# A change to a kernel

A Trainium2 kernel in Tile for eight cores. Each change is traced through the code before it is run; then its result is given, and at the end why.

## The inputs

From the reference program:

~~~python
D_MODEL = 2048
BATCH = 1
SEQ = 512
DEPTH = 1
HEAD_DIM = 64
A_HEADS = 8
A_WIDTH = A_HEADS * HEAD_DIM
DILATED_PAIRS = ((128, 1), (512, 4), (2048, 16))
B_WIDTH = 512
CONV_WIDTH = 31
C_Q_HEADS = 16
C_KV_HEADS = 2
C_WIDTH = C_Q_HEADS * HEAD_DIM
C_WINDOW = 128
MIX_WIDTH = A_WIDTH + B_WIDTH + C_WIDTH
IN_WIDTHS = (A_WIDTH, A_WIDTH, A_WIDTH,
             B_WIDTH, B_WIDTH,
             C_WIDTH, C_KV_HEADS * HEAD_DIM, C_KV_HEADS * HEAD_DIM)
IN_WIDTH = sum(IN_WIDTHS)
D_FF = -(-(8 * D_MODEL) // (3 * 256)) * 256
BLOCK = 128
EPS = 1e-6
kernel_name = "hybrid_dilated_conformer_swa_sink_block"
_drawn_inputs = setup_float32
def setup_float32(seed: int = 0) -> dict:
    key = jax.random.key(0)
    ks = jax.random.split(key, 17)
    f32 = jnp.float32
    nrm = lambda k, shp: jax.random.normal(k, shp, dtype=f32)
    return {
        "x": nrm(ks[0], (BATCH, SEQ, D_MODEL)),
        "norm1_g": 1.0 + 0.02 * nrm(ks[1], (DEPTH, D_MODEL)),
        "w_in": nrm(ks[2], (DEPTH, D_MODEL, IN_WIDTH)) * D_MODEL ** -0.5,
        "a_q_g": 1.0 + 0.02 * nrm(ks[3], (DEPTH, HEAD_DIM)),
        "a_k_g": 1.0 + 0.02 * nrm(ks[4], (DEPTH, HEAD_DIM)),
        "conv_w": nrm(ks[5], (DEPTH, CONV_WIDTH, B_WIDTH)) * CONV_WIDTH ** -0.5,
        "conv_b": 0.02 * nrm(ks[6], (DEPTH, B_WIDTH)),
        "conv_ln_g": 1.0 + 0.02 * nrm(ks[7], (DEPTH, B_WIDTH)),
        "conv_ln_b": 0.02 * nrm(ks[8], (DEPTH, B_WIDTH)),
        "c_q_g": 1.0 + 0.02 * nrm(ks[9], (DEPTH, HEAD_DIM)),
        "c_k_g": 1.0 + 0.02 * nrm(ks[10], (DEPTH, HEAD_DIM)),
        "c_sinks": 0.5 * nrm(ks[11], (DEPTH, C_Q_HEADS)),
        "w_out": nrm(ks[12], (DEPTH, MIX_WIDTH, D_MODEL)) * MIX_WIDTH ** -0.5,
        "norm2_g": 1.0 + 0.02 * nrm(ks[13], (DEPTH, D_MODEL)),
        "w_gate": nrm(ks[14], (DEPTH, D_MODEL, D_FF)) * D_MODEL ** -0.5,
        "w_up": nrm(ks[15], (DEPTH, D_MODEL, D_FF)) * D_MODEL ** -0.5,
        "w_down": nrm(ks[16], (DEPTH, D_FF, D_MODEL)) * D_FF ** -0.5,
    }
def setup_float32(seed=0):
    import zlib
    import numpy as np
    out = dict(_drawn_inputs(seed))
    spreads = {}
    factors = {'norm1_g': 6.191,
     'a_q_g': 8.0,
     'a_k_g': 8.0,
     'conv_b': 17.287,
     'conv_ln_g': 35.366,
     'conv_ln_b': 36.42,
     'c_q_g': 8.0,
     'c_k_g': 8.0,
     'c_sinks': 200.0,
     'norm2_g': 12.438}
    for name, (base, spread) in spreads.items():
        noise = np.random.default_rng([zlib.crc32(name.encode()), seed]).standard_normal(out[name].shape)
        drawn = base * np.exp(spread * noise) if base else spread * noise
        out[name] = __import__('jax').numpy.asarray(drawn.astype(out[name].dtype))
    for name, factor in factors.items():
        out[name] = (out[name] * factor).astype(out[name].dtype)
    return out
def setup_inputs():
    return {k: jnp.asarray(v).astype(jnp.bfloat16) for k, v in setup_float32(0).items()}
~~~

## The kernel

This version passes the check below. Lines that stand in the diff are not repeated here, as marked.

~~~python
import contextlib
import numpy as np
import ml_dtypes
import concourse.bass as bass
from concourse import mybir
BF = mybir.dt.bfloat16
F32 = mybir.dt.float32
FR = mybir.dt.float32r
A = mybir.AluOpType
AF = mybir.ActivationFunctionType
AX = mybir.AxisListType
EPS = 1e-6
NEG = -1e30
GROUP = [list(range(8))]
ALL = ("core_a", "core_b", "hbm")
def input_shard_spec():
    return {
        "conv_w": (None, None, ALL),
        "conv_b": (None, ALL),
        "conv_ln_g": (None, ALL),
        "conv_ln_b": (None, ALL),
        "c_sinks": (None, ALL),
        "w_out": (None, None, ALL),
        "norm2_g": (None, ALL),
        "w_gate": (None, None, ALL),
        "w_up": (None, None, ALL),
        "w_down": (None, None, ALL),
    }
def _tables():
    i = np.arange(128)[:, None]
    j = np.arange(128)[None, :]
    ident = (i == j).astype(np.float32)
    ident2 = (i % 64 == np.arange(64)[None, :]).astype(np.float32)
    blk = (i // 64 == j // 64).astype(np.float32) / 64.0
    def mult(dist):
        m = ((dist >= 0) & (dist <= 128)).astype(np.float32)
        m += ((dist >= 0) & (dist % 4 == 0))
        m += ((dist >= 0) & (dist % 16 == 0))
        return m
    mC = [np.where((128 * d + i - j >= 0) & (128 * d + i - j <= 127), 0.0, NEG) for d in (1, 0)]
    ms = [mult(128 * d + i - j) for d in (3, 2, 1, 0)]
    ln = [np.where(m > 0, np.log(np.maximum(m, 1)), NEG).astype(np.float32) for m in ms]
    hi = [m.astype(ml_dtypes.bfloat16).astype(np.float32) for m in ln]
    lo = [np.where(m > 0, a - b, 0.0) for m, a, b in zip(ms, ln, hi)]
    t1 = np.concatenate([ident, ident2, blk], 1)
    t2 = np.concatenate(mC + hi + lo, 1)
    return t1.astype(ml_dtypes.bfloat16), t2.astype(ml_dtypes.bfloat16)
def kernel(tc, ins, outs):
    nc = tc.nc
    V, S, G, T = nc.vector, nc.scalar, nc.gpsimd, nc.tensor
    out = outs[0]
    t1np, t2np = _tables()
    t1d = nc.inline_tensor(t1np, name="tab1")
    t2d = nc.inline_tensor(t2np, name="tab2")
    dep_info = mybir.DependencyInfo(mybir.DependencyClass.Sync, mybir.DependencyReason.DATA)
    def after(a, b):
        tc.add_manual_dep(a.ins, b.ins.name, dep_info)
    cst = tc.sbuf_pool(name="cst", bufs=1)
# ... lines 59 to 73 stand in the diff
        ones = cp.tile([128, 128], BF, name="ones")
        onesf = cp.tile([128, 128], F32, name="onesf")
        g1 = cp.tile([128, 16], F32, name="g1")
        vec = cp.tile([128, 8], F32, name="vec")
        ckg = cp.tile([128, 64], BF, name="ckg")
        sink = cp.tile([128, 2], BF, name="sink")
        wo = mp.tile([128, 2, 8, 256], BF, name="wo")
        wgu = mp.tile([128, 16, 1408], BF, name="wgu")
        xs = mp.tile([128, 4, 256], BF, name="xs")
        mixAB = mp.tile([128, 512], BF, name="mixAB")
        mixC = mp.tile([128, 512], BF, name="mixC")
        gAB = mp.tile([128, 8, 512], BF, name="gAB")
        gC = mp.tile([128, 8, 512], BF, name="gC")
        x1 = mp.tile([128, 2, 512], BF, name="x1")
        x1g = [mp.tile([128, 2, 256], BF, name=f"x1g{h}") for h in range(2)]
        gX = [mp.tile([128, 8, 512], BF, name=f"gX{h}") for h in range(2)]
        st1 = mp.tile([1, 1024], F32, name="st1")
        gst1 = mp.tile([8, 1024], F32, name="gst1")
        st2 = [mp.tile([1, 256], F32, name=f"st2{h}") for h in range(2)]
        gst2 = [mp.tile([8, 256], F32, name=f"gst2{h}") for h in range(2)]
        RB = mp.tile([128, 512], F32, name="RB")
        coll = tc.collective(
            replica_groups=GROUP,
# ... lines 97 to 103 stand in the diff
                sem_i[0] += 1
                inc = cc.remote_dma_broadcast_einops(dst, src, remote_sem=s, repeat=pattern)
                cc.wait_inc(s, inc, acquire=[dst])
            hT = ep.tile([128, 16, 512], BF, name="hT")
            w = ep.tile([128, 16, 576], BF, name="w")
            t2 = ep.tile([128, 1280], BF, name="t2")
            mskC, mskH, mskL = t2[:, 0:256], t2[:, 256:768], t2[:, 768:1280]
            g1s = ep.tile([16, 128], BF, name="g1s")
            stg = ep.tile([32, 128], BF, name="stg")
            cw = ep.tile([32, 64], BF, name="cw")
            w2 = ep.tile([128, 16], F32, name="w2")
# ... lines 115 to 120 stand in the diff
            dgR = ep.tile([128, 4, 128], F32, name="dgR")
            dgE = ep.tile([128, 4, 128], BF, name="dgE")
            RSB = ep.tile([128, 512], F32, name="RSB")
            qA = ep.tile([64, 512], FR, name="qA")
            kA = ep.tile([64, 512], FR, name="kA")
            qC = ep.tile([64, 2, 512], FR, name="qC")
            kC = ep.tile([64, 512], FR, name="kC")
            vA = ep.tile([128, 4, 64], BF, name="vA")
            vC = ep.tile([128, 4, 64], BF, name="vC")
# ... lines 130 to 139 stand in the diff
            pid = nc.sync.partition_id()
            kv = nc.sync.snap(pid // 4)
            xv = ins["x"][0]
            xr = xv.rearrange("(r p) c -> p r c", p=128)
# ... lines 144 to 162 stand in the diff
            nc.sync.dma_start(out=t2[:], in_=t2d[:, :])
            load_w(448, pid * 64, 64)
            load_w(512, 512 + pid * 64, 64)
            nc.sync.dma_start(out=xs[:], in_=xr[:, :, bass.ds(pid * 256, 256)])
            wov = ins["w_out"][0]
            nc.sync.dma_start(out=wo[:, 1, :, :], in_=wov[1024:2048, :].rearrange("(r p) c -> p r c", p=128))
            nc.sync.dma_start(out=wo[0:64, 0, :, :], in_=wov[0:512, :].rearrange("(r p) c -> p r c", p=64))
            nc.sync.dma_start(out=wo[64:128, 0, :, :], in_=wov[512:1024, :].rearrange("(r p) c -> p r c", p=64))
            wgv = ins["w_gate"][0].rearrange("(k p) c -> p k c", p=128)
            wuv = ins["w_up"][0].rearrange("(k p) c -> p k c", p=128)
            for kc in range(2):
                k8 = slice(kc * 8, kc * 8 + 8)
                nc.sync.dma_start(out=wgu[:, k8, 0:256], in_=wgv[:, k8, 0:256])
                nc.sync.dma_start(out=wgu[:, k8, 768:1024], in_=wuv[:, k8, 0:256])
            gu2 = []
            for kc in range(4):
                k4 = slice(kc * 4, kc * 4 + 4)
                gu2.append(nc.sync.dma_start(out=wgu[:, k4, 256:704], in_=wgv[:, k4, 256:704]))
                gu2.append(nc.sync.dma_start(out=wgu[:, k4, 1024:1408], in_=wuv[:, k4, 256:640]))
            gu2.append(nc.sync.dma_start(out=wgu[:, :, 704:768], in_=wuv[:, :, 640:704]))
            pace = [0]
            def paced(inst):
                if pace[0] < len(gu2):
                    after(gu2[pace[0]], inst)
                    pace[0] += 1
            S.preload_act_table_set(LNEXP)
# ... lines 189 to 194 stand in the diff
                    pb = bankb()
                    for i in range(2):
                        k = c * 4 + j * 2 + i
                        for rb in range(4):
                            T.transpose(pb[:, i * 512 + rb * 128:i * 512 + (rb + 1) * 128], x[:, rb, k * 128:(k + 1) * 128], ident)
                    for i in range(2):
                        k = c * 4 + j * 2 + i
                        if i == 0:
# ... lines 203 to 243 stand in the diff
            skf = cp.tile([128, 2], F32, name="skf")
# ... lines 245 to 258 stand in the diff
                r = wa.tile([128, 512], F32, name="qr")
# ... lines 260 to 285 stand in the diff
                S.activation(kh, kh, AF.Exp, scale=-0.5)
# ... lines 287 to 367 stand in the diff
            var = wa.tile([64, 512], F32, name="var", bufs=1)
# ... lines 369 to 421 stand in the diff
                V.tensor_copy(st2[hf][:], sps[0:1, 0:256])
                bcast(gst2[hf][:], st2[hf][:], "R p f -> S (R p) f")
        with tc.sbuf_pool(name="late", bufs=1, reuse_waits="tile") as lp:
            gA = [[lp.tile([128, 8, 256], BF, name=f"gA{h}{i}") for i in range(5)] for h in range(2)]
            gL = [lp.tile([128, 4, 256], BF, name=f"gL{h}") for h in range(2)]
            gO = [(gAB, gC)[r // 2][:, :, (r % 2) * 256:(r % 2) * 256 + 256] for r in range(4)]
            wd = lp.tile([128, 8, 5, 256], BF, name="wd")
            wdl = lp.tile([128, 4, 256], BF, name="wdl")
            wdv = ins["w_down"][0].rearrange("(r f) c -> r f c", r=8)
            wds = []
            for r in range(8):
                wds.append(nc.sync.dma_start(out=wd[:, r, :, :], in_=wdv[r, 0:640, :].rearrange("(i p) c -> p i c", p=128)))
            wdls = []
            for r in range(8):
                wdls.append(nc.sync.dma_start(out=wdl[r * 16:r * 16 + 16, :, :], in_=wdv[r, 640:704, :].rearrange("(p a) c -> p a c", a=4)))
            coll2 = tc.collective(
                replica_groups=GROUP,
                shared_outs=[t[:] for g in gA for t in g] + [t[:] for t in gL] + [gAB[:], gC[:]],
                sems=16,
            )
            with coll2 as cc:
                sem_i[0] = 0
                def bcast2(dst, src, pattern="R p f -> S p R f", sizes=None):
                    s = cc.sems[sem_i[0]]
                    sem_i[0] += 1
                    inc = cc.remote_dma_broadcast_einops(dst, src, remote_sem=s, repeat=pattern, sizes=sizes)
# ... lines 448 to 460 stand in the diff
                        pg = bank()
                        pgv = pg[:].rearrange("p (t c) -> p t c", t=2)
                        at = wp.tile([128, 256], BF, name="at")
                        if i < 5:
                            for t in range(2):
                                for k in range(16):
                                    T.matmul(pgv[:, t, :], wgu[:, k, t * 768 + i * 128:t * 768 + (i + 1) * 128], gx[:, k, :], start=k == 0, stop=k == 15)
                            gu = wp.tile([128, 2, 256], BF, name="gu")
                            V.tensor_tensor(gu[:], pgv, Rh.unsqueeze(1).to_broadcast([128, 2, 256]), A.mult)
                            sg = wp.tile([128, 256], BF, name="sg")
                            S.activation(sg[:], gu[:, 0, :], AF.Silu)
                            done = V.tensor_tensor(at[:], sg[:], gu[:, 1, :], A.mult)
                            t_ = hf * 6 + i
                            if t_ < 8:
                                after(wds[t_], done)
                                after(wdls[t_], done)
                            bcast2(gA[hf][i][:], at[:])
                        else:
                            for k in range(16):
                                T.matmul(pg[:, 0:256], wgu[:, k, 640:768], gx[:, k, :], start=k == 0, stop=k == 15)
                            gu = wp.tile([64, 2, 256], BF, name="gul")
                            V.tensor_tensor(gu[:, 0, :], pg[0:64, 0:256], Rh[0:64, :], A.mult)
                            V.tensor_tensor(gu[:, 1, :], pg[64:128, 0:256], Rh[64:128, :], A.mult)
                            sg = wp.tile([64, 256], BF, name="sgl")
                            S.activation(sg[:], gu[:, 0, :], AF.Silu)
                            done = V.tensor_tensor(at[0:64, :], sg[:], gu[:, 1, :], A.mult)
                            if hf == 0:
                                after(wds[5], done)
                                after(wdls[5], done)
                            bcast2(gL[hf][:], at[0:64, :],
                                   "R (q a) f -> S (R q) a f", {"a": 4})
                for rb in range(4):
                    hf, r0 = rb // 2, (rb % 2) * 128
                    pd = bank()
                    n = 0
                    for i in range(5):
                        for r_ in range(8):
                            T.matmul(pd[:, 0:256], gA[hf][i][:, r_, r0:r0 + 128], wd[:, r_, i, :], start=n == 0, stop=False)
                            n += 1
                    for m in range(2):
                        T.matmul(pd[:, m * 128:(m + 1) * 128], x1[:, m, rb * 128:(rb + 1) * 128], ident, start=False, stop=False)
                    for a in range(4):
                        T.matmul(pd[:, 0:256], gL[hf][:, a, r0:r0 + 128], wdl[:, a, :], start=False, stop=a == 3)
                    ob = wp.tile([128, 256], BF, name="ob")
                    V.tensor_copy(ob[:], pd[:, 0:256])
                    bcast2(gO[rb], ob[:])
                    nc.sync.dma_start(out=out[0, rb * 128:(rb + 1) * 128, :].rearrange("p (r c) -> p r c", r=8), in_=gO[rb])
~~~

## The check

Each version is built for the chip and then run in the instruction-level simulator with its race detector on. The run must end, and the outputs must be finite and agree with the reference within bounds. A version can fail by a data race, a semaphore race, a deadlock, NaN or inf, wrong values, a read of memory that it has not written, or a refusal by the build. The simulator fills memory that was never written with NaN and refuses most reads of bytes that still belong to an earlier tile. Tile gives a tile its slot at its first write; tiles of one tag take their slots in the order in which the code first writes them, while other ready work may be reordered; a deadlock over slots is found when the kernel is built.

## Change 1, to the kernel above

~~~diff
--- before.py
+++ after.py
@@ -59,15 +59,14 @@
     main = tc.sbuf_pool(name="main", bufs=1)
     wk = tc.sbuf_pool(name="wk", bufs=3)
     stack = contextlib.ExitStack()
-    psp = tc.psum_pool(name="psp", bufs=6)
-    pst = tc.psum_pool(name="pst", bufs=2)
-    with cst as cp, main as mp, wk as wp, psp as pp, pst as pt:
+    psp = tc.psum_pool(name="psp", bufs=8)
+    with cst as cp, main as mp, wk as wp, psp as pp:
         def bank():
             return pp.tile([128, 512], F32, name="bank", tag="bank")
         def bankb():
-            return pt.tile([128, 1024], BF, name="bankb", tag="bankb")
+            return pp.tile([128, 1024], BF, name="bankb", tag="bank")
         LNEXP, SILU = "natural_log_exp_and_others", "silu_and_others"
-        act_order = tc.manual_schedule(engines={mybir.EngineType.Activation})
+        order = tc.manual_schedule(engines={mybir.EngineType.Activation, mybir.EngineType.PE, mybir.EngineType.DVE})
         t1 = cp.tile([128, 320], BF, name="t1")
         ident, ident2, blk = t1[:, 0:128], t1[:, 128:192], t1[:, 192:320]
         identr = cp.tile([128, 128], FR, name="identr")
@@ -97,7 +96,7 @@
             shared_outs=[gAB[:], gC[:], gst1[:], gX[0][:], gX[1][:], gst2[0][:], gst2[1][:]],
             sems=10,
         )
-        with tc.sbuf_pool(name="early", bufs=1) as ep, coll as cc, act_order:
+        with tc.sbuf_pool(name="early", bufs=1) as ep, coll as cc, order:
             sem_i = [0]
             def bcast(dst, src, pattern="R p f -> S p R f"):
                 s = cc.sems[sem_i[0]]
@@ -115,6 +114,7 @@
             Wd = ep.tile([128, 16, 64], BF, name="Wd")
             hp = ep.tile([128, 544], BF, name="hp")
             ss = ep.tile([128, 4], F32, name="ss")
+            ssp = ep.tile([128, 8], F32, name="ssp")
             msx = ep.tile([128, 4], F32, name="msx")
             e2x = ep.tile([128, 4], F32, name="e2x")
             rs = ep.tile([128, 4], F32, name="rs")
@@ -130,10 +130,10 @@
             ckn = ep.tile([128, 4, 64], FR, name="ckn")
             px = stack.enter_context(tc.sbuf_pool(name="px", bufs=1))
             x = px.tile([128, 4, 2048], BF, name="x")
+            S.dma_start(out=t1[:], in_=t1d[:, :])
             S.dma_start(out=g1s[:], in_=ins["norm1_g"][0].rearrange("(k p) -> k p", p=128))
-            S.dma_start(out=t1[:], in_=t1d[:, :])
-            V.memset(stg[:], 0.0)
-            V.memset(cw[:], 0.0)
+            G.memset(stg[:], 0.0)
+            G.memset(cw[:], 0.0)
             V.memset(ones[:], 1.0)
             V.memset(onesf[:], 1.0)
             V.memset(hp[:], 0.0)
@@ -144,19 +144,32 @@
             wi = ins["w_in"][0].rearrange("(k p) c -> p k c", p=128)
             def load_w(c0, off, n, k0=0, k1=16):
                 nc.sync.dma_start(out=w[:, k0:k1, c0:c0 + n], in_=wi[:, k0:k1, bass.ds(off, n)])
-            for c in range(4):
-                nc.sync.dma_start(out=x[:, :, c * 512:c * 512 + 512], in_=xr[:, :, c * 512:c * 512 + 512])
-                if c % 2:
-                    load_w(0, 1536 + pid * 64, 64, c * 4 - 4, c * 4 + 4)
-                    load_w(64, 2048 + pid * 64, 64, c * 4 - 4, c * 4 + 4)
+            def load_x(c0, c1):
+                nc.sync.dma_start(out=x[:, :, c0:c1], in_=xr[:, :, c0:c1])
+            load_x(0, 256)
+            load_x(256, 512)
+            load_x(512, 1024)
+            load_w(0, 1536 + pid * 64, 64, 0, 8)
+            load_w(64, 2048 + pid * 64, 64, 0, 8)
+            load_x(1024, 1536)
+            load_x(1536, 2048)
+            load_w(0, 1536 + pid * 64, 64, 8, 16)
+            load_w(64, 2048 + pid * 64, 64, 8, 16)
             G.dma_start(out=cw[0:31, :], in_=ins["conv_w"][0])
+            G.dma_start(out=sink[:], in_=ins["c_sinks"][0:1, :].to_broadcast([128, 2]))
             G.dma_start(out=stg[0:2, :], in_=ins["norm2_g"][0].rearrange("(k p) -> k p", p=128))
-            for row, c0, nm in ((2, 0, "a_q_g"), (2, 64, "a_k_g"), (3, 0, "c_q_g"), (3, 64, "c_q_g"),
-                                (4, 0, "conv_b"), (5, 0, "conv_ln_g"), (6, 0, "conv_ln_b")):
-                G.dma_start(out=stg[row:row + 1, c0:c0 + 64], in_=ins[nm][0:1, :])
-            G.dma_start(out=ckg[:], in_=ins["c_k_g"][0:1, :].to_broadcast([128, 64]))
-            G.dma_start(out=sink[:], in_=ins["c_sinks"][0:1, :].to_broadcast([128, 2]))
-            load_w(128, 2560 + pid * 128, 128)
+            def small(q, row, c0, nm):
+                q.dma_start(out=stg[row:row + 1, c0:c0 + 64], in_=ins[nm][0:1, :])
+            small(G, 4, 0, "conv_b")
+            small(G, 5, 0, "conv_ln_g")
+            small(G, 6, 0, "conv_ln_b")
+            load_w(128, 2560 + pid * 128, 128, 0, 8)
+            load_w(128, 2560 + pid * 128, 128, 8, 16)
+            small(nc.sync, 3, 0, "c_q_g")
+            small(nc.sync, 3, 64, "c_q_g")
+            small(nc.sync, 2, 0, "a_q_g")
+            small(nc.sync, 2, 64, "a_k_g")
+            nc.sync.dma_start(out=ckg[:], in_=ins["c_k_g"][0:1, :].to_broadcast([128, 64]))
             load_w(256, 1024 + pid * 64, 64)
             load_w(320, 3712 + kv * 64, 64)
             load_w(384, 3584 + kv * 64, 64)
@@ -189,6 +202,8 @@
             pv = bankb()
             T.transpose(pv[:, 0:16], g1s[:, :], ident[0:16, 0:16])
             V.tensor_copy(g1[:], pv[:, 0:16])
+            junk = px.tile([128, 2048], BF, name="junk")
+            junkv = px.tile([128, 512], BF, name="junkv")
             ug = bank()
             for c in range(4):
                 for j in range(2):
@@ -203,41 +218,46 @@
                             V.tensor_scalar(hT[:, k, :], pb[:, 0:512], g1[:, k:k + 1], None, A.mult)
                         else:
                             S.activation(hT[:, k, :], pb[:, 512:1024], AF.Copy, scale=g1[:, k:k + 1])
-                if c % 2:
-                    for k in range(c * 4 - 4, c * 4 + 4):
-                        T.matmul(ug[:], w[:, k, 0:128], hT[:, k, :], start=k == 0, stop=k == 15)
-            junk = px.tile([128, 2048], BF, name="junk")
-            for rb in range(2):
-                S.activation(junk[:], x[:, rb, :], AF.Square, accum_out=ss[:, rb:rb + 1])
-                V.scalar_tensor_tensor(x[:, rb + 2, :], x[:, rb + 2, :], 1.0, x[:, rb + 2, :], A.mult, A.mult, accum_out=ss[:, rb + 2:rb + 3])
+                cs = slice(c * 512, c * 512 + 512)
+                S.activation(junk[:, 0:512], x[:, 2, cs], AF.Square, accum_out=ssp[:, c:c + 1])
+                V.scalar_tensor_tensor(junkv[:], x[:, 3, cs], 1.0, x[:, 3, cs], A.mult, A.mult, accum_out=ssp[:, 4 + c:5 + c])
+                if c == 1:
+                    for k in range(8):
+                        T.matmul(ug[:], w[:, k, 0:128], hT[:, k, :], start=k == 0, stop=False)
+            S.activation(junk[:], x[:, 0, :], AF.Square, accum_out=ss[:, 0:1])
+            V.scalar_tensor_tensor(x[:, 1, :], x[:, 1, :], 1.0, x[:, 1, :], A.mult, A.mult, accum_out=ss[:, 1:2])
+            V.tensor_reduce(ss[:, 2:4], ssp[:].rearrange("p (a b) -> p a b", a=2), AX.X, A.add)
             V.tensor_scalar(msx[:], ss[:], 1.0 / 2048, EPS, A.mult, A.add)
             S.activation(rs[:], msx[:], AF.Ln)
             S.activation(rs[:], rs[:], AF.Exp, scale=-0.5)
             idb = ident.unsqueeze(1).to_broadcast([128, 4, 128])
             V.tensor_tensor(dgR[:], idb, rs[:].unsqueeze(2).to_broadcast([128, 4, 128]), A.mult)
             V.tensor_scalar(e2x[:], msx[:], EPS, None, A.mult)
+            V.tensor_tensor(dgE[:], idb, e2x[:].unsqueeze(2).to_broadcast([128, 4, 128]), A.mult)
+            for k in range(8, 16):
+                T.matmul(ug[:], w[:, k, 0:128], hT[:, k, :], start=False, stop=k == 15)
             rsb = bank()
             T.matmul(rsb[:], onesf[:], dgR[:].rearrange("p a b -> p (a b)"), start=True, stop=True)
             S.copy(RSB[:], rsb[:])
+            pv = bankb()
+            T.transpose(pv[0:64, 32:64], cw[:, :], ident[0:32, 0:32])
+            T.transpose(pv[:, 0:32], stg[:, :], ident[0:32, 0:32])
+            V.tensor_scalar(w2[0:64, :], pv[0:64, 32:64:2], 1.0, None, A.mult)
+            V.tensor_scalar(w2[64:128, :], pv[0:64, 33:64:2], 1.0, None, A.mult)
+            V.tensor_tensor(Wd[:], ident2.unsqueeze(1).to_broadcast([128, 16, 64]),
+                            w2[:].unsqueeze(2).to_broadcast([128, 16, 64]), A.mult)
             stack.close()
             wa = stack.enter_context(tc.sbuf_pool(name="wa", bufs=2, reuse_waits="tile"))
-            S.preload_act_table_set(SILU)
+            def sigmoid(dst, src, tmp):
+                V.tensor_scalar(tmp, src, -80.0, None, A.max)
+                S.activation(tmp, tmp, AF.Exp, scale=-1.0)
+                S.activation(tmp, tmp, AF.Ln, bias=1.0)
+                S.activation(dst, tmp, AF.Exp, scale=-1.0)
             ugs = wa.tile([128, 512], F32, name="ugs", bufs=1)
             V.tensor_tensor(ugs[:], ug[:], RSB[:], A.mult)
-            th = wa.tile([64, 512], BF, name="th", bufs=1)
-            S.activation(th[:], ugs[64:128, :], AF.Tanh, scale=0.5)
-            V.scalar_tensor_tensor(hp[0:64, 30:542], th[:], 1.0, ugs[0:64, :], A.add, A.mult)
-            V.tensor_copy(hp[64:128, 0:543], hp[0:64, 1:544])
-            V.tensor_tensor(dgE[:], idb, e2x[:].unsqueeze(2).to_broadcast([128, 4, 128]), A.mult)
-            S.preload_act_table_set(LNEXP)
-            pv = bankb()
-            T.transpose(pv[:, 0:32], stg[:, :], ident[0:32, 0:32])
+            th = wa.tile([64, 512], F32, name="th", bufs=1)
+            sigmoid(th[:], ugs[64:128, :], th[:])
             V.tensor_copy(vec[:], pv[:, 0:8])
-            T.transpose(pv[0:64, 32:64], cw[:, :], ident[0:32, 0:32])
-            V.tensor_scalar(w2[0:64, :], pv[0:64, 32:64:2], 0.5, None, A.mult)
-            V.tensor_scalar(w2[64:128, :], pv[0:64, 33:64:2], 0.5, None, A.mult)
-            V.tensor_tensor(Wd[:], ident2.unsqueeze(1).to_broadcast([128, 16, 64]),
-                            w2[:].unsqueeze(2).to_broadcast([128, 16, 64]), A.mult)
             qs = cp.tile([128, 2], F32, name="qs")
             V.tensor_scalar(qs[:], vec[:, 2:4], 0.125, None, A.mult)
             V.tensor_copy(identr[:], ident)
@@ -245,14 +265,35 @@
             V.tensor_copy(skf[:], sink[:])
             nsk = cp.tile([128, 2], F32, name="nsk")
             V.tensor_scalar(nsk[:], sink[:], -1.0, None, A.mult)
+            V.tensor_tensor(hp[0:64, 30:542], th[:], ugs[0:64, :], A.mult)
+            V.tensor_copy(hp[64:128, 0:543], hp[0:64, 1:544])
             def proj(c0):
                 ps = bank()
                 for k in range(16):
-                    T.matmul(ps[:], w[:, k, c0:c0 + 128], hT[:, k, :], start=k == 0, stop=k == 15)
-                return ps
-            def norm_stat(ps):
-                sq = wa.tile([128, 512], BF, name="sq")
-                S.activation(sq[:], ps[:], AF.Square)
+                    yield T.matmul(ps[:], w[:, k, c0:c0 + 128], hT[:, k, :], start=k == 0, stop=k == 15)
+                yield ps
+            def conv():
+                yp = bank()
+                for i in range(16):
+                    yield T.matmul(yp[0:64, :], Wd[:, i, :], hp[:, 2 * i:2 * i + 512], start=i == 0, stop=i == 15)
+                yield yp
+            def o_windowed(hf):
+                po = bank()
+                n = 0
+                for m in range(2):
+                    pm = po[:, m * 256:(m + 1) * 256]
+                    for b in range(2):
+                        T.matmul(pm[:, b * 128:(b + 1) * 128], xs[:, hf * 2 + b, m * 128:(m + 1) * 128], ident, start=m + b == 0, stop=False, skip_group_check=True)
+                for m in range(2):
+                    pm = po[:, m * 256:(m + 1) * 256]
+                    for k in range(8):
+                        yield T.matmul(pm, wo[:, 1, k, m * 128:(m + 1) * 128], gC[:, k, hf * 256:hf * 256 + 256], start=False, stop=False, skip_group_check=True)
+                yield po
+            def fill(g, n):
+                for _ in range(n):
+                    r = next(g)
+                return r
+            def norm_stat(sq):
                 mp_ = bank()
                 T.matmul(mp_[:], ones[:], dgE[:].rearrange("p a b -> p (a b)"), start=True, stop=False)
                 T.matmul(mp_[:], blk, sq[:], start=False, stop=True)
@@ -260,26 +301,24 @@
                 S.activation(r[:], mp_[:], AF.Ln)
                 S.activation(r[:], r[:], AF.Exp, scale=-0.5)
                 return r
-            ps = proj(128)
-            r = norm_stat(ps)
-            for h in range(2):
-                hs = slice(h * 64, h * 64 + 64)
-                V.scalar_tensor_tensor(qC[:, h, :], ps[hs, :], qs[hs, 1:2], r[hs, :], A.mult, A.mult)
+            psC = fill(proj(128), 17)
+            sq = wa.tile([128, 512], BF, name="sq")
+            S.activation(sq[:], psC[:], AF.Square)
             kss = ep.tile([128, 4], F32, name="kss")
-            prs = []
-            for h2 in range(2):
-                pr = bank()
-                prv = pr[:, 0:384].rearrange("p (b c) -> p b c", b=2)
-                prs.append(prv)
-                for b in range(2):
-                    rb = h2 * 2 + b
-                    for k in range(16):
-                        T.matmul(prv[:, b, :], hT[:, k, rb * 128:(rb + 1) * 128], w[:, k, 256:448], start=k == 0, stop=k == 15)
+            prs = [None] * 2
+            def vck(rb):
+                if rb % 2 == 0:
+                    pr = bank()
+                    prs[rb // 2] = pr[:, 0:384].rearrange("p (b c) -> p b c", b=2)
+                prv = prs[rb // 2][:, rb % 2, :]
+                for k in range(16):
+                    T.matmul(prv, hT[:, k, rb * 128:(rb + 1) * 128], w[:, k, 256:448], start=k == 0, stop=k == 15)
+            def ck_norm(h2):
+                prv = prs[h2]
                 for b in range(2):
                     rb = h2 * 2 + b
                     ks = wa.tile([128, 64], BF, name="ks")
                     S.activation(ks[:], prv[:, b, 128:192], AF.Square, accum_out=kss[:, rb:rb + 1])
-                    V.tensor_scalar(vC[:, rb, :], prv[:, b, 64:128], rs[:, rb:rb + 1], None, A.mult)
                 kh = kss[:, h2 * 2:h2 * 2 + 2]
                 V.scalar_tensor_tensor(kh, kh, 1.0 / 64, e2x[:, h2 * 2:h2 * 2 + 2], A.mult, A.add)
                 S.activation(kh, kh, AF.Ln)
@@ -287,81 +326,149 @@
                 for b in range(2):
                     rb = h2 * 2 + b
                     V.scalar_tensor_tensor(ckn[:, rb, :], prv[:, b, 128:192], kss[:, rb:rb + 1], ckg[:], A.mult, A.mult)
+            def ck_T(h2):
                 kp = bank()
                 for b in range(2):
                     T.matmul(kp[0:64, b * 128:(b + 1) * 128], ckn[:, h2 * 2 + b, :], identr[:], start=True, stop=True)
                 S.copy(kC[:, h2 * 256:h2 * 256 + 256], kp[0:64, 0:256])
+            def v_copy(h2):
                 for b in range(2):
                     rb = h2 * 2 + b
-                    V.tensor_scalar(vA[:, rb, :], prv[:, b, 0:64], rs[:, rb:rb + 1], None, A.mult)
-            def softmax_T(sp, H, nk, hasmax, tag):
-                nkb = nk // 128
-                spv = sp[:, 0:H * nk].rearrange("p (h c) -> p h c", h=H)
-                negM = wa.tile([128, H], F32, name="negM" + tag)
-                V.tensor_reduce(negM[:], spv, AX.X, A.max, negate=True)
-                if hasmax:
-                    V.tensor_tensor(negM[:], negM[:], nsk[:], A.min)
-                    es = wa.tile([128, H], F32, name="es")
-                    V.tensor_tensor(es[:], negM[:], skf[:], A.add)
-                P = wa.tile([128, H, nk], BF, name="P" + tag, padded_shape=[128, H, 512 // H])
-                den = wa.tile([128, H], F32, name="den" + tag)
-                for h in range(H):
-                    S.activation(P[:, h, :], spv[:, h, :], AF.Exp, bias=negM[:, h:h + 1], accum_out=den[:, h:h + 1])
-                if hasmax:
-                    S.activation(es[:], es[:], AF.Exp)
-                    V.tensor_tensor(den[:], den[:], es[:], A.add)
-                V.reciprocal(den[:], den[:])
-                dg = wa.tile([128, H, 128], BF, name="dg" + tag)
-                V.tensor_tensor(dg[:], ident.unsqueeze(1).to_broadcast([128, H, 128]), den[:].unsqueeze(2).to_broadcast([128, H, 128]), A.mult)
-                tp = bank()
-                for kb in range(nkb):
+                    V.tensor_scalar(vC[:, rb, :], prs[h2][:, b, 64:128], rs[:, rb:rb + 1], None, A.mult)
+                    V.tensor_scalar(vA[:, rb, :], prs[h2][:, b, 0:64], rs[:, rb:rb + 1], None, A.mult)
+            class Unit:
+                def __init__(self, qb, dil):
+                    self.qb, self.dil = qb, dil
+                    self.H = 1 if dil else 2
+                    self.k0 = 0 if dil else max(qb - 1, 0)
+                    self.nk = (qb + 1 - self.k0) * 128
+                def scores(self):
+                    qb, nk, k0 = self.qb, self.nk, self.k0
+                    self.sp = sp = bank()
+                    if self.dil:
+                        T.matmul(sp[:, 0:nk], ident, mskH[:, 512 - nk:512], start=True, stop=False)
+                        T.matmul(sp[:, 0:nk], ident, mskL[:, 512 - nk:512], start=False, stop=False)
+                        T.matmul(sp[:, 0:nk], qA[:, qb * 128:(qb + 1) * 128], kA[:, 0:nk], start=False, stop=True)
+                        return
+                    for h in range(2):
+                        T.matmul(sp[:, h * nk:(h + 1) * nk], ident, mskC[:, 256 - nk:256], start=h == 0, stop=False, skip_group_check=True)
+                    for h in range(2):
+                        T.matmul(sp[:, h * nk:(h + 1) * nk], qC[:, h, qb * 128:(qb + 1) * 128], kC[:, k0 * 128:k0 * 128 + nk],
+                                 start=False, stop=h == 1, skip_group_check=True)
+                def exps(self):
+                    H, nk, tag = self.H, self.nk, "CA"[self.dil]
+                    spv = self.sp[:, 0:H * nk].rearrange("p (h c) -> p h c", h=H)
+                    negM = wa.tile([128, H], F32, name="negM" + tag)
+                    V.tensor_reduce(negM[:], spv, AX.X, A.max, negate=True)
+                    if not self.dil:
+                        V.tensor_tensor(negM[:], negM[:], nsk[:], A.min)
+                        self.es = es = wa.tile([128, H], F32, name="es")
+                        V.tensor_tensor(es[:], negM[:], skf[:], A.add)
+                    self.P = wa.tile([128, H, 512 // H], BF, name="P" + tag)
+                    self.den = wa.tile([128, H], F32, name="den" + tag)
                     for h in range(H):
-                        o = (kb * H + h) * 128
-                        T.matmul(tp[:, o:o + 128], P[:, h, kb * 128:(kb + 1) * 128], dg[:, h, :], start=True, stop=True)
-                pT = wa.tile([128, 512], BF, name="pT" + tag)
-                n = nkb * H * 128
-                return pT, tp, n
-            def attC(qb, op):
-                k0 = max(qb - 1, 0)
-                nk = (qb + 1 - k0) * 128
-                sp = bank()
-                for h in range(2):
-                    T.matmul(sp[:, h * nk:(h + 1) * nk], qC[:, h, qb * 128:(qb + 1) * 128], kC[:, k0 * 128:k0 * 128 + nk],
-                             start=h == 0, stop=False, skip_group_check=True)
-                for h in range(2):
-                    T.matmul(sp[:, h * nk:(h + 1) * nk], ident, mskC[:, 256 - nk:256], start=False, stop=h == 1, skip_group_check=True)
-                pT, tp, n = softmax_T(sp, 2, nk, True, "C")
-                paced(V.tensor_copy(pT[:, 0:n], tp[:, 0:n]))
-                c = (qb % 2) * 256
-                for kb in range(nk // 128):
-                    T.matmul(op[0:64, c:c + 256], vC[:, k0 + kb, :], pT[:, kb * 256:kb * 256 + 256], start=kb == 0, stop=kb == nk // 128 - 1)
-            for hf in range(2):
-                op = bank()
-                for u in range(2):
-                    attC(hf * 2 + u, op)
+                        S.activation(self.P[:, h, 0:nk], spv[:, h, :], AF.Exp, bias=negM[:, h:h + 1], accum_out=self.den[:, h:h + 1])
+                    if not self.dil:
+                        S.activation(es[:], es[:], AF.Exp)
+                def diag(self):
+                    H, den = self.H, self.den
+                    if not self.dil:
+                        V.tensor_tensor(den[:], den[:], self.es[:], A.add)
+                    V.reciprocal(den[:], den[:])
+                    self.dg = wa.tile([128, H, 128], BF, name="dg" + "CA"[self.dil])
+                    for h in range(H):
+                        V.tensor_scalar(self.dg[:, h, :], ident, den[:, h:h + 1], None, A.mult)
+                def turn(self):
+                    H, nkb = self.H, self.nk // 128
+                    tp = bank()
+                    for kb in range(nkb):
+                        for h in range(H):
+                            o = (kb * H + h) * 128
+                            T.matmul(tp[:, o:o + 128], self.P[:, h, kb * 128:(kb + 1) * 128], self.dg[:, h, :], start=True, stop=True)
+                    self.pT = wa.tile([128, 512], BF, name="pT" + "CA"[self.dil])
+                    n = nkb * H * 128
+                    if self.dil:
+                        paced(V.tensor_copy(self.pT[:, 0:n], tp[:, 0:n]))
+                    else:
+                        paced(S.copy(self.pT[:, 0:n], tp[:, 0:n]))
+                def values(self, op):
+                    n, H, nkb = self.H * 128, self.H, self.nk // 128
+                    c = (self.qb % 2) * n
+                    vv = vA if self.dil else vC
+                    for kb in range(nkb):
+                        T.matmul(op[0:64, c:c + n], vv[:, self.k0 + kb, :], self.pT[:, kb * n:kb * n + n], start=kb == 0, stop=kb == nkb - 1)
+            def outC(hf, op):
                 opv = op[0:64, :].rearrange("p (b h c) -> p h b c", b=2, h=2)
                 for h in range(2):
                     V.tensor_copy(mixC[h * 64:h * 64 + 64, hf * 256:hf * 256 + 256].rearrange("p (b c) -> p b c", b=2), opv[:, h])
                 bcast(gC[:, :, hf * 256:hf * 256 + 256], mixC[:, hf * 256:hf * 256 + 256])
-            yp = bank()
-            for i in range(16):
-                T.matmul(yp[0:64, :], Wd[:, i, :], hp[:, 2 * i:2 * i + 512], start=i == 0, stop=i == 15)
+            U = [Unit(qb, False) for qb in range(4)]
+            cv, pa = conv(), proj(448)
+            vck(0)
+            r = norm_stat(sq)
+            vck(1)
+            ck_norm(0)
+            for h in range(2):
+                hs = slice(h * 64, h * 64 + 64)
+                V.scalar_tensor_tensor(qC[:, h, :], psC[hs, :], qs[hs, 1:2], r[hs, :], A.mult, A.mult)
+            vck(2)
+            ck_T(0)
+            v_copy(0)
+            U[0].scores()
+            U[1].scores()
+            U[0].exps()
+            U[1].exps()
+            vck(3)
+            U[0].diag()
+            U[0].turn()
+            ck_norm(1)
+            fill(cv, 4)
+            U[1].diag()
+            U[1].turn()
+            ck_T(1)
+            op = bank()
+            U[0].values(op)
+            fill(cv, 4)
+            U[2].scores()
+            U[3].scores()
+            U[1].values(op)
+            U[2].exps()
+            outC(0, op)
+            v_copy(1)
+            U[3].exps()
+            yp = fill(cv, 9)
+            U[2].diag()
+            U[2].turn()
             y = ep.tile([64, 512], BF, name="y")
             ysq = ep.tile([64, 512], BF, name="ysq")
             V.tensor_scalar(y[:], yp[0:64, :], vec[0:64, 4:5], None, A.add)
+            fill(pa, 4)
+            U[3].diag()
+            U[3].turn()
             V.tensor_tensor(ysq[:], y[:], y[:], A.mult)
+            op = bank()
+            U[2].values(op)
+            fill(pa, 4)
+            U[3].values(op)
+            outC(1, op)
+            sps = bank(), bank()
             for j, t in enumerate((y, ysq)):
-                sp = bank()
-                T.matmul(sp[0:1, :], ones[0:64, 0:1], t[:], start=True, stop=True)
-                V.tensor_copy(st1[:, j * 512:(j + 1) * 512], sp[0:1, :])
+                T.matmul(sps[j][0:1, :], ones[0:64, 0:1], t[:], start=True, stop=True)
+            S.copy(st1[:, 0:512], sps[0][0:1, :])
+            V.tensor_copy(st1[:, 512:1024], sps[1][0:1, :])
             bcast(gst1[:], st1[:], "R p f -> S (R p) f")
-            psA = proj(448)
-            r = norm_stat(psA)
+            psA = fill(pa, 9)
+            sq = wa.tile([128, 512], BF, name="sq")
+            S.activation(sq[:], psA[:], AF.Square)
+            oc = [o_windowed(0), o_windowed(1)]
+            po = [None, None]
+            fill(oc[0], 4)
+            r = norm_stat(sq)
+            fill(oc[0], 6)
             V.scalar_tensor_tensor(qA[:], psA[0:64, :], qs[0:64, 0:1], r[0:64, :], A.mult, A.mult)
             V.scalar_tensor_tensor(kA[:], psA[64:128, :], vec[64:128, 2:3], r[64:128, :], A.mult, A.mult)
-            mu = bank()
+            mu, e2 = bank(), bank()
             T.matmul(mu[0:64, :], onesf[0:8, 0:64], gst1[:, 0:512], start=True, stop=True)
-            e2 = bank()
             T.matmul(e2[0:64, :], onesf[0:8, 0:64], gst1[:, 512:1024], start=True, stop=True)
             mus = wa.tile([64, 512], F32, name="mus", bufs=1)
             V.tensor_scalar(mus[:], mu[0:64, :], 1.0 / 512, None, A.mult)
@@ -369,53 +476,60 @@
             V.tensor_tensor(var[:], mus[:], mus[:], A.mult)
             V.scalar_tensor_tensor(var[:], e2[0:64, :], 1.0 / 512, var[:], A.mult, A.subtract)
             V.tensor_scalar(var[:], var[:], 0.0, EPS, A.max, A.add)
+            U = [Unit(qb, True) for qb in range(4)]
+            U[0].scores()
+            U[1].scores()
             S.activation(var[:], var[:], AF.Ln)
             S.activation(var[:], var[:], AF.Exp, scale=-0.5)
+            U[0].exps()
+            U[1].exps()
+            po[0] = fill(oc[0], 7)
+            U[0].diag()
+            U[0].turn()
             V.tensor_tensor(mus[:], y[:], mus[:], A.subtract)
             V.tensor_tensor(mus[:], mus[:], var[:], A.mult)
-            S.preload_act_table_set(SILU)
-            S.activation(mixAB[64:128, :], mus[:], AF.Silu, scale=vec[0:64, 5:6], bias=vec[0:64, 6:7])
-            S.preload_act_table_set(LNEXP)
+            U[1].diag()
+            U[2].scores()
+            U[1].turn()
+            U[2].exps()
+            op = bank()
+            U[0].values(op)
+            U[1].values(op)
+            V.tensor_scalar(mus[:], mus[:], vec[0:64, 5:6], vec[0:64, 6:7], A.mult, A.add)
+            paced(V.tensor_copy(mixAB[0:64, 0:256], op[0:64, 0:256]))
+            bcast(gAB[0:64, :, 0:256], mixAB[0:64, 0:256])
+            sigmoid(var[:], mus[:], var[:])
+            V.tensor_tensor(mixAB[64:128, :], mus[:], var[:], A.mult)
             bcast(gAB[64:128, :, :], mixAB[64:128, :])
-            def attA(qb, op):
-                nk = (qb + 1) * 128
-                sp = bank()
-                T.matmul(sp[:, 0:nk], qA[:, qb * 128:(qb + 1) * 128], kA[:, 0:nk], start=True, stop=False)
-                T.matmul(sp[:, 0:nk], ident, mskH[:, 512 - nk:512], start=False, stop=False)
-                T.matmul(sp[:, 0:nk], ident, mskL[:, 512 - nk:512], start=False, stop=True)
-                pT, tp, n = softmax_T(sp, 1, nk, False, "A")
-                paced(V.tensor_copy(pT[:, 0:n], tp[:, 0:n]))
-                c = (qb % 2) * 128
-                for kb in range(qb + 1):
-                    T.matmul(op[0:64, c:c + 128], vA[:, kb, :], pT[:, kb * 128:kb * 128 + 128], start=kb == 0, stop=kb == qb)
-            for hf in range(2):
-                op = bank()
-                for u in range(2):
-                    attA(hf * 2 + u, op)
-                paced(V.tensor_copy(mixAB[0:64, hf * 256:hf * 256 + 256], op[0:64, 0:256]))
-                bcast(gAB[0:64, :, hf * 256:hf * 256 + 256], mixAB[0:64, hf * 256:hf * 256 + 256])
+            U[3].scores()
+            U[2].diag()
+            U[2].turn()
+            U[3].exps()
+            fill(oc[1], 4)
+            U[3].diag()
+            U[3].turn()
+            op = bank()
+            U[2].values(op)
+            fill(oc[1], 4)
+            U[3].values(op)
+            V.tensor_copy(mixAB[0:64, 256:512], op[0:64, 0:256])
+            bcast(gAB[0:64, :, 256:512], mixAB[0:64, 256:512])
+            po[1] = fill(oc[1], 9)
             stack.close()
             for hf in range(2):
                 c0 = hf * 256
-                po = bank()
-                n = 0
-                for t, src in ((1, gC), (0, gAB)):
-                    for m in range(2):
-                        pm = po[:, m * 256:(m + 1) * 256]
-                        for k in range(8):
-                            T.matmul(pm, wo[:, t, k, m * 128:(m + 1) * 128], src[:, k, c0:c0 + 256], start=n == 0, stop=False, skip_group_check=True)
-                            n += 1
-                        if t == 1:
-                            for b in range(2):
-                                T.matmul(pm[:, b * 128:(b + 1) * 128], xs[:, hf * 2 + b, m * 128:(m + 1) * 128], ident, start=False, stop=False, skip_group_check=True)
+                for m in range(2):
+                    pm = po[hf][:, m * 256:(m + 1) * 256]
+                    for k in range(8):
+                        T.matmul(pm, wo[:, 0, k, m * 128:(m + 1) * 128], gAB[:, k, c0:c0 + 256], start=False, stop=m == 1 and k == 7, skip_group_check=True)
                 sps = bank()
                 for m in range(2):
-                    pm = po[:, m * 256:(m + 1) * 256]
+                    pm = po[hf][:, m * 256:(m + 1) * 256]
                     S.activation(x1g[hf][:, m, :], pm, AF.Copy, scale=vec[:, m:m + 1])
                     V.tensor_copy(x1[:, m, c0:c0 + 256], pm)
                 bcast(gX[hf][:], x1g[hf][:].rearrange("p m r -> p (m r)"))
                 for m in range(2):
-                    pm = po[:, m * 256:(m + 1) * 256]
+                    pm = po[hf][:, m * 256:(m + 1) * 256]
                     sq1 = wp.tile([128, 256], BF, name="sq1")
                     S.activation(sq1[:], pm, AF.Square)
                     T.matmul(sps[0:1, 0:256], ones[:, 0:1], sq1[:], start=m == 0, stop=m == 1)
@@ -448,13 +562,14 @@
                     cc.wait_inc(s, inc, acquire=[dst])
                 for hf in range(2):
                     c0 = hf * 256
-                    rs = bank()
-                    T.matmul(rs[:, 0:256], onesf[0:8, :], gst2[hf][:], start=True, stop=True)
+                    rs2 = bank()
+                    T.matmul(rs2[:, 0:256], onesf[0:8, :], gst2[hf][:], start=True, stop=True)
                     rt = wp.tile([128, 256], F32, name="rt")
-                    V.tensor_scalar(rt[:], rs[:, 0:256], 1.0 / 2048, EPS, A.mult, A.add)
-                    S.preload_act_table_set(LNEXP)
+                    V.tensor_scalar(rt[:], rs2[:, 0:256], 1.0 / 2048, EPS, A.mult, A.add)
                     S.activation(rt[:], rt[:], AF.Ln)
                     S.activation(RB[:, c0:c0 + 256], rt[:], AF.Exp, scale=-0.5)
+                for hf in range(2):
+                    c0 = hf * 256
                     Rh = RB[:, c0:c0 + 256]
                     gx = gX[hf][:].rearrange("p r (m c) -> p (r m) c", m=2)
                     for i in range(6):
~~~

### Trace

1. The hunks, in order.
   - Pools: `psp` 6 and `pst` 2 become one pool of 8; `bank` and `bankb` share tag "bank". The manual order now covers Activation, PE and DVE.
   - `ssp` [128,8] F32 is added to `early`.
   - `t1` loads first; the memsets of `stg` and `cw` move to `G`.
   - Loads of `x`, `w` and the small vectors are split and moved between queues.
   - `junk` moves up; `junkv` [128,512] BF is added to `px`.
   - Partial sums of squares go to `ssp`; `ug` is accumulated in two pieces.
   - Sigmoid from Exp/Ln replaces Tanh; `th` becomes F32; the `w2` factor goes from 0.5 to 1.0.
   - `proj`, `conv` and `o_windowed` become generators; attention becomes `Unit`.
   - The LayerNorm tail, `mixAB` and the broadcasts are reordered.
   - The output projection uses `po[hf]`; both `RB` halves are computed before the gate loop.

2. PSUM capacity. `bank` is 512×4 = 2048 bytes and `bankb` is 1024×2 = 2048 bytes, so each slot is one bank and 8 fill the 8 banks of the Trainium skill's PSUM page. The three ordered engines follow code order, so a first write is stuck only if eight earlier tiles still have a later accessor.
   - Projection loop: `ug` plus a transient `pb`.
   - At `psC`: `ug` and `pv` already have their readers earlier (`ugs`, `vec`).
   - At `U[3].scores()`: `yp`, `prs[1]`, `op`, sp2, sp3, five.
   - At `U[2].turn()`: `yp`, sp3, tp; sp2 and op are already read.
   - At the dilated `U[1].scores()`: `po[0]`, `mu`, `e2`, sp0, sp1, five.
   - At the end: `po[0]`, `po[1]`, `sps`, three.
   The peak is well below eight, so no slot cycle appears.

3. Generator counts. `proj` yields 16 matmuls and then `ps`: 17. `psC` takes 17. `cv` takes 4+4+9 = 17, `pa` 4+4+9 = 17, `oc[0]` 4+6+7 = 17, `oc[1]` 4+4+9 = 17. Each last `next` returns the bank, and no matmul is dropped.

4. Accumulation bits. In `o_windowed` only `start=m + b == 0` clears the bank. The other three residual products meet clear bits and overwrite, and the `wo` products add. The late `gAB` products add with `start=False`. In `scores`, only h = 0 starts; h = 1 finds clear bits. Interleaved groups such as `po[0]` and `op` are separate tiles in separate banks. `vck(1)` starts in the bank of `vck(0)` after that group has stopped, and clearing bits leaves data. Values hold.

5. Rotating SBUF slots, two per tag. `U[2].exps()` takes the P slot of unit 0, whose last reader `U[0].turn()` is earlier; unit 3 follows `U[1].turn()`. `es` of unit 0 is read in `U[0].diag()` before `U[2].exps()`. For the dilated units, `U[2].exps()` follows `U[1].turn()`. `pT` of units 0 and 1 is read by `values` before unit 2's or 3's copy reuses it, except dilated unit 2: its `turn` comes after both `values(op)` calls. This closes.

6. Semaphores and pacing. First collective: `gC` 2, `gst1` 1, `gAB` 3, `gX` 2, `gst2` 2, total 10, equal to `sems=10`. `paced` is called 4 (windowed) + 4 (dilated) + 1 (`mixAB` first half) = 9, and `gu2` holds 4×2+1 = 9. Every DMA is still paced, and the instruction it waits on needs none of those weights.

7. Sums and statistics. `ssp` columns 0-3 hold row block 2 and 4-7 row block 3 for c = 0..3; the reduction with a=2, b=4 gives `ss[:, 2:4]`. Columns 0 and 1 come from the full-row squares. The in-place write to `x[:, 1, :]` comes after all transposes in code, so the tracked WAR order covers it. `ug` stays open over c = 1 to the second loop: k = 0..7, then 8..15 with stop at 15.

8. Sigmoid. The old form was (tanh(b/2)+1)·a with weights halved; the new one is sigmoid(b)·a with weights at 1.0, equal. With the clamp, exp(80) is about 5.5e34, finite in fp32; Ln gives about 80 and exp(-80) stays finite. `th` is written in full before `hp` reads it. The two-input DVE products read partitions 0-63 on both sides. `mixAB[64:128]` is value times sigmoid, as Silu was. How the builder supplies the float `bias=1.0` is not printed.

9. SBUF space. `th` grows from 1024 to 2048 bytes and `ssp` adds 32. Is the total near the limit? The tiles are all printed, so it is added per partition, each slot padded to 32 bytes.
   - `cst`: 640+512+256+512+64+32+128+32 and `qs`, `skf`, `nsk` 96 = 2272.
   - `main`: `wo` 8192, `wgu` 45056, `xs` 2048, mixes 2048, `gAB`+`gC` 16384, `x1` 2048, `x1g` 2048, `gX` 16384, `st1`+`gst1` 8192, `st2`+`gst2` 4096, `RB` 2048 = 108544.
   - `wk`, three of each: `sq1` 512, `rt` 1024, `at` 512, `gu` 1024, `sg` 512, `gul` 1024, `sgl` 512, `ob` 512 = 5632, times 3 = 16896.
   - `early`: `hT` 16384, `w` 18432, `t2` 2560, `g1s`/`stg`/`cw`/`w2` 704, `Wd` 2048, `hp` 1088, five small 160, `dgR` 2048, `dgE` 1024, `RSB` 2048, `qA`+`kA` 4096, `qC` 4096, `kC` 2048, `vA`+`vC` 1024, `ckn` 1024, `kss` 32, `y`+`ysq` 2048 = 60864.
   - `wa`: `ugs` 2048, `th` 2048, `sq` 2048, `qr` 4096, `ks` 256, five small pairs 320, P 4096, `dg` 1536, `pT` 4096, `mus`+`var` 4096 = 24640. It replaces `px` (16384+4096+1024 = 21504), which is smaller.

10. Sum: 2272+108544+16896+60864+24640 = 213216. The Trainium skill's SBUF page gives 224 KiB active less 16 KiB of descriptor scratch, about 208 KiB = 212992. The total is 224 bytes over. Before the change it was 213216 − 1024 − 32 = 212160, which fits by 832, consistent with the passing version. The growth of `th` alone crosses the line. Without 32-byte padding the small tiles would save 436 bytes and the sum would be 212780, which fits; so the finding rests on the padding rule and on the exact reserve.

11. Remaining places. `late` is 40960+4096+20480+2048 = 67584, less than `early` plus `wa`. The `RB` loop writes both halves before `Rh` is read, and `rs2` is private to it. `stg` and `cw` are cleared by `G` before their row DMAs, an overlap that is tracked.

12. Weighing. The dataflow, bank lifetimes, counts and semaphores all close. The only fault found is space: when `wa` opens above `early`, the padded total passes 208 KiB by 224 bytes because of the F32 `th`. This would be met at build, before any run. The margin is thin and depends on the padding, so a pass remains possible. The forecast is a refusal by the build for lack of SBUF space.

Verdict before the run: the build refuses it (chance of passing: 40 in 100).

### Result

The version was refused by the build.

~~~text
ValueError: Not enough space for pool "wa" with 24.0625 kb per partition, max_allocated=0 in MemoryType.SB. There was 23.6875 kb per partition left
Pool allocated at kernel.py:280
~~~

## Trying a fix

Steps 9 and 10 found it: the message's 24.0625 kb for pool "wa" is the counted 24640 bytes, against 23.6875 kb, 24256 bytes, left, so 384 are missing. A repair must free them; `th` is dead before `mus` exists, so one slot serves both.

~~~diff
--- before.py
+++ after.py
@@ -256,5 +256,5 @@
             ugs = wa.tile([128, 512], F32, name="ugs", bufs=1)
             V.tensor_tensor(ugs[:], ug[:], RSB[:], A.mult)
-            th = wa.tile([64, 512], F32, name="th", bufs=1)
+            th = wa.tile([64, 512], F32, name="th", tag="mus", bufs=1)
             sigmoid(th[:], ugs[64:128, :], th[:])
             V.tensor_copy(vec[:], pv[:, 0:8])
@@ -471,5 +471,5 @@
             T.matmul(mu[0:64, :], onesf[0:8, 0:64], gst1[:, 0:512], start=True, stop=True)
             T.matmul(e2[0:64, :], onesf[0:8, 0:64], gst1[:, 512:1024], start=True, stop=True)
-            mus = wa.tile([64, 512], F32, name="mus", bufs=1)
+            mus = wa.tile([64, 512], F32, name="mus", tag="mus", bufs=1)
             V.tensor_scalar(mus[:], mu[0:64, :], 1.0 / 512, None, A.mult)
             var = wa.tile([64, 512], F32, name="var", bufs=1)
~~~

The shared slot takes 2048 bytes off `wa`: 22592 against 24256 leaves 1664 spare. The F32 sigmoid stays. The last reader of `th` is the product into `hp`, and `mus` is first written much later in the same ordered DVE stream, so no slot cycle arises. Remaining risk is a fault that the allocation error hid, such as the float `bias=1.0`, the new schedule or an accuracy limit. A pass is more likely than not. Chance of passing: 77 in 100.

The patched version stopped with an error in the simulator.

~~~text
concourse.bass_interp.WorkerFailure: Worker process crashed during simulation: 1 (exit code 1), 2 (exit code 1), 3 (exit code 1), 4 (exit code 1), 5 (exit code 1), 6 (exit code 1), 7 (exit code 1), 8 (exit code 1)
Worker 1 raised AssertionError: Valid range for Ln on the Scalar Engine is [-1.8446744073709552e19, 1.8446744073709552e19], got 3.3250905e19
(The other workers' errors are in this exception's `raised`, and on stderr.)
~~~

### A second try, on top of the first

The first fault is gone: the build passes and the simulation starts, and another fault that it hid now shows. The message bounds the operand of Ln at 1.8446744073709552e19 and gives 3.3250905e19 as what arrived, here from worker 1. `sigmoid` clamps at -80.0, applies Exp with scale -1.0 and then Ln with `bias=1.0`, so its Ln operand can reach exp(80) + 1, about 5.5e34. The bound is about exp(44.36); the reported number is about exp(44.95), a source near -44.95 that the clamp lets through. Step 8 asked only whether fp32 stays finite. The repair has to keep the operand under the bound while the sigmoid stays negligible. Clamping at -40.0 in `sigmoid` gives at most about 2.4e17, and serves both its calls, on `ugs` and on `mus`.

~~~diff
--- before.py
+++ after.py
@@ -250,5 +250,5 @@
             wa = stack.enter_context(tc.sbuf_pool(name="wa", bufs=2, reuse_waits="tile"))
             def sigmoid(dst, src, tmp):
-                V.tensor_scalar(tmp, src, -80.0, None, A.max)
+                V.tensor_scalar(tmp, src, -40.0, None, A.max)
                 S.activation(tmp, tmp, AF.Exp, scale=-1.0)
                 S.activation(tmp, tmp, AF.Ln, bias=1.0)
~~~

Ln now receives between 1 and about 2.4e17, inside the bound, at both calls. Below -40 the sigmoid stays at about 4e-18 instead of falling further; times a value of some hundreds, this is far below bfloat16 resolution of the other outputs. No tile, count or order changes. What remains is a later fault that the assertion hid, in the rearranged attention or the output projection, or the accuracy of Ln near 1. A pass is likely. Chance of passing: 82 in 100.

The patched version passed the check.

The run confirms that the shared slot and the clamp at -40.0 pass together; the patched version was not run on a chip. The patch cures both faults. Only the sigmoid's tail below -40 is given up, and by the stated bound a clamp only a little above -44.36 would also keep the operand of Ln in range; one much nearer zero would change the sigmoid. The explicit `tag="mus"` on `mus` was not tested alone. "Step 8 asked only whether fp32 stays finite" is false: it also says "Ln gives about 80".

## Why change 1 failed

By the message, a pool must fit in what the open pools leave. Before the change the BF `th` kept `wa` at 23616 bytes with 672 to spare; `ssp` alone, at 32, would still have fitted.

The second rule comes from the simulator's assertion: the operand of Ln must lie within its stated range, which is far narrower than fp32's. Before the change Tanh and Silu did this work, and no such exponential went into Ln.

On a chip. The build refuses this version, so no program exists and nothing reaches a chip.

The trace in hindsight. The forecast was right, by the right cause, for the version as run. Steps 9 and 10 decided it: 24640 bytes for `wa` agrees exactly with the message.

Step 10 is false in "224 bytes over": the message gives 384. It is false in "fits by 832": 672. The printed pools leave 24416 of 212992 bytes, 160 more than the message; what takes those 160 is not printed. Step 12 repeats 224.

Step 8 is false in "Ln gives about 80": the simulator refuses such an operand, as the first try's run showed. Step 12's "The dataflow, bank lifetimes, counts and semaphores all close" therefore left a second fault unseen, in the values that reach Ln.

Step 2 is false in "`yp`, sp3, tp": `U[3].exps()` reads sp3 before `U[2].turn()`, leaving two. It is also false in "`po[0]`, `mu`, `e2`, sp0, sp1, five": `mu` and `e2` are read before the dilated `U[0].scores()`, leaving three. Neither changes the peak of five. Step 5 is false in "except dilated unit 2": that unit's `turn` comes after both `values(op)` calls, so it obeys the rule and is no exception.

The message settles the doubt about padding. The patched version keeps `bias=1.0` and passes, which settles that doubt too.

To carry over. When a tile changes from BF to F32 in a pool that opens above others already nearly filling SBUF, add up every open pool with each slot padded to 32 bytes, and treat a margin of a few hundred bytes as undecided, since the builder may hold space that the printed tiles do not show. When a function is rebuilt from Exp and Ln, check the operand against the range that Ln accepts, not only against fp32.
